# A change to a kernel

A Trainium2 kernel in Tile. Each change is traced through the code before it is run; then its result is given, and at the end why.

## The inputs

From the reference program:

~~~python
D_MODEL = 2048
BATCH = 1
SEQ = 256
DEPTH = 1
HEAD_DIM = 128
N_FOX = 6
N_SB = 6
N_MEM = 4
N_MEM_TOK = 256
D_FF = 5632
CONV_W = 3
BLOCK_Q = 128
N_BRANCH = 3
EPS = 1e-6
FOX_W = N_FOX * HEAD_DIM
SB_W = N_SB * HEAD_DIM
MEM_W = N_MEM * HEAD_DIM
IN_COLS = 3 * FOX_W + N_FOX + 3 * SB_W + MEM_W + N_BRANCH * D_MODEL
kernel_name = 'fox_stickbreak_memory_gated_hybrid'
_drawn_inputs = setup_inputs
def setup_inputs(seed: int = 0) -> dict:
    key = jax.random.key(seed)
    ks = jax.random.split(key, 24)
    f32 = jnp.float32
    nrm = lambda k, shape, fan_in: jax.random.normal(k, shape, f32) * (fan_in ** -0.5)
    gain = lambda k, shape: 1.0 + 0.05 * jax.random.normal(k, shape, f32)
    x = jax.random.normal(ks[0], (BATCH, SEQ, D_MODEL), f32)
    mem = jax.random.normal(ks[1], (BATCH, N_MEM_TOK, D_MODEL), f32)
    b_forget = (jnp.linspace(1.0, 6.0, N_FOX, dtype=f32)[None, :]
                + 0.1 * jax.random.normal(ks[4], (DEPTH, N_FOX), f32))
    return {
        'x': x,
        'mem': mem,
        'g_mix': gain(ks[2], (DEPTH, D_MODEL)),
        'w_in': nrm(ks[3], (DEPTH, D_MODEL, IN_COLS), D_MODEL),
        'b_forget': b_forget,
        'g_q_fox': gain(ks[5], (DEPTH, HEAD_DIM)),
        'g_k_fox': gain(ks[6], (DEPTH, HEAD_DIM)),
        'g_mem': gain(ks[7], (DEPTH, D_MODEL)),
        'w_mem_kv': nrm(ks[8], (DEPTH, D_MODEL, 2 * MEM_W), D_MODEL),
        'g_q_mem': gain(ks[9], (DEPTH, HEAD_DIM)),
        'g_k_mem': gain(ks[10], (DEPTH, HEAD_DIM)),
        'w_br_fox': nrm(ks[11], (DEPTH, FOX_W, D_MODEL), FOX_W),
        'w_br_sb': nrm(ks[12], (DEPTH, SB_W, D_MODEL), SB_W),
        'w_br_mem': nrm(ks[13], (DEPTH, MEM_W, D_MODEL), MEM_W),
        'b_gate': 0.01 * jax.random.normal(ks[14], (DEPTH, N_BRANCH, D_MODEL), f32),
        'w_out': nrm(ks[15], (DEPTH, D_MODEL, D_MODEL), D_MODEL),
        'g_ffn': gain(ks[16], (DEPTH, D_MODEL)),
        'w_up': nrm(ks[17], (DEPTH, D_MODEL, 2 * D_FF), D_MODEL),
        'conv_w': nrm(ks[18], (DEPTH, CONV_W, 2 * D_FF), CONV_W),
        'conv_b': 0.01 * jax.random.normal(ks[19], (DEPTH, 2 * D_FF), f32),
        'w_down': nrm(ks[20], (DEPTH, D_FF, D_MODEL), D_FF),
    }
def setup_inputs(seed=0):
    import zlib
    import numpy as np
    out = dict(_drawn_inputs(seed))
    spreads = {}
    factors = {'g_q_fox': 6.513,
     'g_k_fox': 7.273,
     'g_mem': 8.0,
     'g_q_mem': 8.0,
     'g_k_mem': 8.0,
     'b_gate': 8.0,
     'conv_b': 29.339,
     'g_ffn': 5.923}
    for name, (base, spread) in spreads.items():
        noise = np.random.default_rng([zlib.crc32(name.encode()), seed]).standard_normal(out[name].shape)
        drawn = base * np.exp(spread * noise) if base else spread * noise
        out[name] = __import__('jax').numpy.asarray(drawn.astype(out[name].dtype))
    for name, factor in factors.items():
        out[name] = (out[name] * factor).astype(out[name].dtype)
    return out
~~~

## The kernel

This version passes the check below.

~~~python
from collections import deque
from contextlib import ExitStack
import concourse.bass as bass
import concourse.tile as tile
from concourse import mybir
from concourse.masks import make_identity
from concourse._compat import with_exitstack
F32 = mybir.dt.float32
F32R = mybir.dt.float32r
AF = mybir.ActivationFunctionType
ALU = mybir.AluOpType
AX = mybir.AxisListType
P = 128
S = 256
NT = S // P
D = 2048
KT = D // P
HD = 128
N_FOX, N_SB, N_MEM = 6, 6, 4
FOX_W, SB_W, MEM_W = N_FOX * HD, N_SB * HD, N_MEM * HD
D_FF = 5632
FT = D_FF // P
EPS = 1e-6
SCALE = HD ** -0.5
NEG = -3.0e38
C_LOGIT = 3 * FOX_W
C_SB = C_LOGIT + N_FOX
C_MQ = C_SB + 3 * SB_W
C_GATE = C_MQ + MEM_W
PIECE = 1024
WBUFS = 4
SBUFS = 3
BLOCKS = 15
WINDOW = 2
@with_exitstack
def hybrid_block(
    ctx: ExitStack,
    tc: tile.TileContext,
    x: bass.AP,
    mem: bass.AP,
    g_mix: bass.AP,
    w_in: bass.AP,
    b_forget: bass.AP,
    g_q_fox: bass.AP,
    g_k_fox: bass.AP,
    g_mem: bass.AP,
    w_mem_kv: bass.AP,
    g_q_mem: bass.AP,
    g_k_mem: bass.AP,
    w_br_fox: bass.AP,
    w_br_sb: bass.AP,
    w_br_mem: bass.AP,
    b_gate: bass.AP,
    w_out: bass.AP,
    g_ffn: bass.AP,
    w_up: bass.AP,
    conv_w: bass.AP,
    conv_b: bass.AP,
    w_down: bass.AP,
    out: bass.AP,
):
    nc = tc.nc
    nc.scalar.preload_act_table_set("natural_log_exp_and_others")
    cst = ctx.enter_context(tc.tile_pool(name="cst", bufs=1))
    wp = ctx.enter_context(tc.tile_pool(name="wp", bufs=WBUFS))
    xt_pool = ctx.enter_context(tc.tile_pool(name="xt_pool", bufs=1))
    sm = ctx.enter_context(tc.tile_pool(name="sm", bufs=4))
    pp = ctx.enter_context(tc.tile_pool(name="pp", bufs=8, space=bass.MemoryType.PSUM))
    def bank(name):
        return pp.tile([P, 512], F32, tag="bank", name=name)
    waiting, active = deque(), []
    def later(gen):
        waiting.append(gen)
    def tick():
        while waiting and len(active) < WINDOW:
            active.append([waiting.popleft(), 0])
        for a in list(active):
            if a[1] > 0:
                a[1] -= 1
                continue
            try:
                a[1] = next(a[0]) or 0
            except StopIteration:
                active.remove(a)
    issued = set()
    def until(*names):
        while not issued.issuperset(names):
            yield
    def finish():
        while waiting or active:
            tick()
    def piece(src, a, n, name):
        raw = wp.tile([P, PIECE], F32, tag="raw", name=f"raw_{name}")
        hi = wp.tile([P, PIECE], F32R, tag="hi", bufs=SBUFS, name=f"hi_{name}")
        lo = wp.tile([P, PIECE], F32R, tag="lo", bufs=SBUFS, name=f"lo_{name}")
        m = a * n
        nc.sync.dma_start(raw[:, :m].rearrange("p (a n) -> p a n", a=a), src)
        nc.scalar.copy(hi[:, :m], raw[:, :m])
        nc.vector.tensor_tensor(lo[:, :m], raw[:, :m], hi[:, :m].bitcast(F32), ALU.subtract)
        return (
            hi[:, :m].rearrange("p (a n) -> p a n", a=a),
            lo[:, :m].rearrange("p (a n) -> p a n", a=a),
        )
    def product(x_of, w, nk, n0, n, name, before=None, first_step=2):
        ps = [bank(f"{name}_{t}") for t in range(NT)]
        wv = w.rearrange("(k p) n -> p k n", p=P)
        k = 0
        while k < nk:
            a = min(first_step if k < 2 else 2, nk - k)
            wh, wl = piece(wv[:, k : k + a, n0 : n0 + n], a, n, f"{name}_{k}")
            if before is not None:
                before(k)
            for j in range(a):
                first, last = k + j == 0, k + j == nk - 1
                xk = x_of(k + j)
                for t in range(NT):
                    xh = xk[:, t * P : (t + 1) * P]
                    xl = xk[:, S + t * P : S + (t + 1) * P]
                    o = ps[t][:, :n]
                    nc.tensor.matmul(o, lhsT=xh, rhs=wh[:, j, :], start=first, stop=False)
                    nc.tensor.matmul(o, lhsT=xl, rhs=wh[:, j, :], start=False, stop=False)
                    nc.tensor.matmul(o, lhsT=xh, rhs=wl[:, j, :], start=False, stop=last)
            tick()
            k += a
        return ps
    def split_to(dst, src, g=None):
        if g is None:
            nc.scalar.copy(dst[:, :S], src)
            nc.vector.tensor_tensor(dst[:, S:], src, dst[:, :S].bitcast(F32), ALU.subtract)
        else:
            nc.scalar.activation(dst[:, :S], src, AF.Copy, scale=g)
            nc.vector.scalar_tensor_tensor(
                dst[:, S:], src, g, dst[:, :S].bitcast(F32), ALU.mult, ALU.subtract
            )
    def transposed(dst, src, g, k, name):
        ps = bank(f"{name}_{k}")
        for j in range(2):
            for t in range(NT):
                nc.tensor.transpose(
                    ps[:, j * S + t * P : j * S + (t + 1) * P], src[:, t, (k + j) * P : (k + j + 1) * P], ident
                )
        for j in range(2):
            split_to(dst[:, k + j, :], ps[:, j * S : (j + 1) * S], g(k + j))
    ident = cst.tile([P, P], F32, name="ident")
    make_identity(nc, ident)
    xres = cst.tile([P, NT, D], F32, name="xres")
    xv = x[0].rearrange("(t p) d -> p t d", p=P)
    mv = mem[0].rearrange("(t p) d -> p t d", p=P)
    memres = xt_pool.tile([P, NT, D], F32, tag="xt", name="memres")
    def load_rows(q, srcs, name):
        n = sum(r for _, r in srcs)
        rows = cst.tile([n, P], F32, name=f"rows_{name}")
        at_row = 0
        for src, r in srcs:
            q.dma_start(rows[at_row : at_row + r, :], src)
            at_row += r
        return rows
    def to_columns(rows, dst, name):
        n = rows.shape[0]
        ps = bank(f"cols_{name}")
        nc.tensor.transpose(ps[:, :n], rows, ident[:n, :n])
        nc.vector.tensor_copy(dst, ps[:, :n])
    tiles_of = lambda g: g.rearrange("(k p) -> k p", p=P)
    def mem_piece(k):
        nc.sync.dma_start(memres[:, :, k * P : (k + 2) * P], mv[:, :, k * P : (k + 2) * P])
    rows_mem = load_rows(nc.scalar, [(tiles_of(g_mem[0]), KT)], "mem")
    mem_piece(0)
    rows_mix = load_rows(
        nc.scalar,
        [(tiles_of(g_mix[0]), KT), (tiles_of(g_ffn[0]), KT)] + [(g, 1) for g in (g_q_fox, g_k_fox, g_q_mem, g_k_mem)],
        "mix",
    )
    bfor = cst.tile([P, N_FOX], F32, name="bfor")
    nc.scalar.dma_start(bfor, b_forget[0].partition_broadcast(P))
    taps_rows = [load_rows(nc.scalar, [(tiles_of(r), 2 * FT)], f"taps{j}")
                 for j, r in enumerate((conv_w[0, 0], conv_w[0, 1], conv_w[0, 2], conv_b[0]))]
    ones = cst.tile([P, P], F32, name="ones")
    nc.gpsimd.memset(ones, 1.0)
    upto = cst.tile([P, P], F32, name="upto")
    nc.gpsimd.affine_select(
        upto, ones, pattern=[[1, P]], compare_op=ALU.is_ge, fill=0.0, base=0, channel_multiplier=-1
    )
    after = cst.tile([P, P], F32, name="after")
    nc.gpsimd.affine_select(
        after, ones, pattern=[[-1, P]], compare_op=ALU.is_gt, fill=0.0, base=0, channel_multiplier=1
    )
    qscale = cst.tile([P, 1], F32, name="qscale")
    nc.vector.memset(qscale, SCALE)
    gmem_c = cst.tile([P, KT], F32, name="gmem_c")
    to_columns(rows_mem, gmem_c, "mem")
    gmix_c = cst.tile([P, 2 * KT + 4], F32, name="gmix_c")
    gmem = lambda k: gmem_c[:, k : k + 1]
    gmix = lambda k: gmix_c[:, k : k + 1]
    gffn = lambda k: gmix_c[:, KT + k : KT + k + 1]
    gh = cst.tile([P, 4], F32, name="gh")
    taps = cst.tile([P, 4, 2 * FT], F32, name="taps")
    def constants():
        to_columns(rows_mix, gmix_c, "mix")
        for c, s in enumerate((SCALE, 1.0, SCALE, 1.0)):
            nc.vector.tensor_scalar_mul(gh[:, c : c + 1], gmix_c[:, 2 * KT + c : 2 * KT + c + 1], s)
        yield
        for j in range(4):
            to_columns(taps_rows[j], taps[:, j], f"taps{j}")
            yield
    def rsqrt_mean(dst, ss, n, count, name):
        a = sm.tile([P, 16], F32, tag="nwa", name=f"nwa_{name}")
        t = sm.tile([P, 16], F32, tag="nwt", name=f"nwt_{name}")
        y = sm.tile([P, 16], F32, tag="nwy", name=f"nwy_{name}")
        a, t, y = a[:, :n], t[:, :n], y[:, :n]
        nc.vector.tensor_scalar(a, ss, 1.0 / count, EPS, ALU.mult, ALU.add)
        nc.scalar.activation(t, a, AF.Ln)
        nc.scalar.activation(y, t, AF.Exp, scale=-0.5)
        nc.vector.tensor_tensor(t, y, y, ALU.mult)
        nc.vector.scalar_tensor_tensor(t, t, -0.5, a, ALU.mult, ALU.mult)
        nc.vector.scalar_tensor_tensor(dst, t, 1.5, y, ALU.add, ALU.mult)
    def square_part(ss, src, n, name):
        for t in range(NT):
            junk = sm.tile([P, 512], F32, tag="junk", bufs=2, name=f"junk_{name}_{t}_{n}")
            nc.scalar.activation(
                junk, src[:, t, n * 512 : (n + 1) * 512], AF.Square, accum_out=ss[:, t, n : n + 1]
            )
    def row_rstd(dst, ss, name):
        tot = sm.tile([P, NT], F32, tag="tot", name=f"tot_{name}")
        nc.vector.tensor_reduce(tot, ss, AX.X, ALU.add)
        rsqrt_mean(dst, tot, NT, D, name)
    rstd = cst.tile([P, NT], F32, name="rstd")
    rstd_m = cst.tile([P, NT], F32, name="rstd_m")
    rstd_f = cst.tile([P, NT], F32, name="rstd_f")
    ssm = cst.tile([P, NT, 4], F32, name="ssm")
    ssx = cst.tile([P, NT, 4], F32, name="ssx")
    ssf = cst.tile([P, NT, 4], F32, name="ssf")
    mix = ctx.enter_context(ExitStack())
    op = mix.enter_context(tc.tile_pool(name="op", bufs=1))
    bp = mix.enter_context(tc.tile_pool(name="bp", bufs=BLOCKS))
    gp = mix.enter_context(tc.tile_pool(name="gp", bufs=3))
    def block(name, dt=F32):
        return bp.tile([P, 1024], dt, tag="blk", name=name)
    def heads_of(b):
        return b.rearrange("p (h s) -> p h s", h=4)
    def rows_of(b):
        return b.rearrange("p (t n) -> p t n", t=NT)
    def plain_heads(ps, rs, name):
        y = rows_of(block(f"y_{name}"))
        for t in range(NT):
            nc.scalar.activation(y[:, t], ps[t], AF.Copy, scale=rs[:, t : t + 1])
        return y
    def norm_heads(ps, rs, name):
        y = plain_heads(ps, rs, name)
        ss = sm.tile([P, NT * 4], F32, tag="hss", name=f"hss_{name}")
        for t in range(NT):
            sq = sm.tile([P, 512], F32, tag="junk", bufs=2, name=f"sq_{name}_{t}")
            nc.scalar.activation(sq, y[:, t], AF.Square)
            nc.vector.tensor_reduce(
                ss[:, t * 4 : (t + 1) * 4], sq.rearrange("p (h d) -> p h d", h=4), AX.X, ALU.add
            )
        r = sm.tile([P, NT * 4], F32, tag="hr", name=f"hr_{name}")
        rsqrt_mean(r, ss, NT * 4, HD, name)
        for t in range(NT):
            yt = y[:, t].rearrange("p (h d) -> p h d", h=4)
            nc.vector.tensor_tensor(
                yt, yt, r[:, t * 4 : (t + 1) * 4].unsqueeze(2).to_broadcast([P, 4, HD]), ALU.mult
            )
        return y
    def heads_T(y, dst, gs, delay, name):
        yield delay
        for pr in range(2):
            ps = bank(f"hT_{name}_{pr}")
            for j in range(2):
                for t in range(NT):
                    h = 2 * pr + j
                    nc.tensor.transpose(
                        ps[:, j * S + t * P : j * S + (t + 1) * P], y[:, t, h * HD : (h + 1) * HD], ident
                    )
            out_v = dst[:, 2 * pr : 2 * pr + 2].rearrange("p h s -> p (h s)")
            if gs[pr] is None:
                nc.vector.tensor_copy(out_v, ps)
            else:
                nc.vector.tensor_scalar(out_v, ps, gs[pr], None, ALU.mult)
            if pr == 0:
                yield
        issued.add(name)
    memT = op.tile([P, KT, 2 * S], F32R, tag="ot", name="memT")
    transposed(memT, memres, gmem, 0, "mT")
    def next_mem(k):
        if k == 0:
            for kk in range(2, KT, 2):
                mem_piece(kk)
        if k % 2 == 0 and k + 2 < KT:
            transposed(memT, memres, gmem, k + 2, "mT")
    def mem_squares():
        for j in range(4):
            yield 1
            square_part(ssm, memres, j, "m")
        row_rstd(rstd_m, ssm, "m")
    later(mem_squares())
    ps = product(lambda k: memT[:, k], w_mem_kv[0], KT, 0, MEM_W, "mk", before=next_mem, first_step=1)
    for j in range(4):
        c = slice(j * 512, (j + 1) * 512)
        nc.sync.dma_start(xres[:, :, c], xv[:, :, c])
    finish()
    kmT = heads_of(block("kmT"))
    y = norm_heads(ps, rstd_m, "mk")
    xT = xt_pool.tile([P, KT, 2 * S], F32R, tag="xt", name="xT")
    def x_parts():
        for k in range(0, KT, 2):
            transposed(xT, xres, gmix, k, "xT")
            yield
        for j in range(4):
            square_part(ssx, xres, j, "x")
            yield
        row_rstd(rstd, ssx, "x")
    later(constants())
    later(heads_T(y, kmT, (gh[:, 3:4], gh[:, 3:4]), 2, "mk"))
    tick()
    later(x_parts())
    ps = product(lambda k: memT[:, k], w_mem_kv[0], KT, MEM_W, MEM_W, "mv")
    vm = rows_of(block("vm"))
    for t in range(NT):
        nc.scalar.activation(vm[:, t], ps[t], AF.Copy, scale=rstd_m[:, t : t + 1])
    proj = lambda n0, n, name: product(lambda k: xT[:, k], w_in[0], KT, n0, n, name)
    oT = op.tile([P, N_FOX + N_SB + N_MEM, 2 * S], F32R, tag="ot", name="oT")
    def softmax_rows(dst, src, name):
        nm = sm.tile([P, 1], F32, tag="nm", name=f"nm_{name}")
        nc.vector.tensor_reduce(nm, src, AX.X, ALU.max, negate=True)
        rs = sm.tile([P, 1], F32, tag="rs", name=f"rs_{name}")
        nc.scalar.activation(dst, src, AF.Exp, bias=nm, accum_out=rs)
        nc.vector.reciprocal(rs, rs)
        nc.vector.tensor_scalar(dst, dst, rs, None, ALU.mult)
    def weighted(pT, v, h, oh, o):
        c = slice((h % 4) * HD, (h % 4 + 1) * HD)
        vh = v[h // 4]
        nc.tensor.matmul(o[:, :S], lhsT=vh[:, 0, c], rhs=pT[:, :S], start=True, stop=False)
        nc.tensor.matmul(o[:, P:S], lhsT=vh[:, 1, c], rhs=pT[:, S : S + P], start=False, stop=True)
        split_to(oT[:, oh, :], o[:, :S])
    ps = proj(C_MQ, MEM_W, "mq")
    finish()
    qm = heads_of(block("qm"))
    y = norm_heads(ps, rstd, "mq")
    later(heads_T(y, qm, (gh[:, 2:3], gh[:, 2:3]), 2, "mq"))
    def mem_head(h):
        yield from until("mk", "mq")
        b = block(f"sm_{h}")
        s = b[:, : NT * S].rearrange("p (i s) -> p i s", i=NT)
        pT = b[:, NT * S :].rearrange("p (j s) -> p j s", j=NT)
        sp = bank(f"spm_{h}")
        for i in range(NT):
            nc.tensor.matmul(
                sp[:, i * S : (i + 1) * S], lhsT=qm[:, h, i * P : (i + 1) * P], rhs=kmT[:, h], start=True, stop=True
            )
        for i in range(NT):
            softmax_rows(s[:, i], sp[:, i * S : (i + 1) * S], f"m{h}_{i}")
        yield 2
        tp = bank(f"tpm_{h}")
        for i in range(NT):
            for j in range(NT):
                nc.tensor.transpose(tp[:, j * S + i * P : j * S + (i + 1) * P], s[:, i, j * P : (j + 1) * P], ident)
        nc.vector.tensor_copy(b[:, NT * S :], tp)
        yield
        for j in range(NT):
            nc.tensor.matmul(
                sp[:, :S], lhsT=vm[:, j, h * HD : (h + 1) * HD], rhs=pT[:, j], start=j == 0, stop=j == NT - 1
            )
        split_to(oT[:, N_FOX + N_SB + h, :], sp[:, :S])
    qk = [None] * 3
    vf = [None] * 2
    for c in range(3):
        ps = proj(c * 512, 512, f"f{c}")
        qk[c] = heads_of(block(f"qk_fox{c}"))
        y = norm_heads(ps, rstd, f"f{c}")
        gs = [gh[:, 0:1] if 4 * c + 2 * pr < N_FOX else gh[:, 1:2] for pr in range(2)]
        if c == 0:
            for h in range(N_MEM):
                later(mem_head(h))
        later(heads_T(y, qk[c], gs, 2, f"f{c}"))
    ps = proj(1536, 512, "f3")
    vf[0] = rows_of(block("vf0"))
    for t in range(NT):
        nc.scalar.activation(vf[0][:, t], ps[t], AF.Copy, scale=rstd[:, t : t + 1])
    ps = proj(2048, 262, "f4")
    vf[1] = rows_of(block("vf1"))
    fl = cst.tile([P, NT, N_FOX], F32, name="fl")
    for t in range(NT):
        nc.scalar.activation(vf[1][:, t, :256], ps[t][:, :256], AF.Copy, scale=rstd[:, t : t + 1])
        nc.vector.scalar_tensor_tensor(
            fl[:, t], ps[t][:, 256:262], rstd[:, t : t + 1], bfor, ALU.mult, ALU.add
        )
    lf = cst.tile([P, NT, N_FOX], F32, name="lf")
    ab = cst.tile([P, NT, N_FOX], F32, name="ab")
    cq = cst.tile([P, NT, N_FOX], F32, name="cq")
    nc.scalar.activation(ab, fl, AF.Abs)
    nc.scalar.activation(ab, ab, AF.Exp, scale=-1.0)
    nc.scalar.activation(ab, ab, AF.Ln, bias=1.0)
    nc.vector.scalar_tensor_tensor(lf, fl, 0.0, ab, ALU.min, ALU.subtract)
    def running_sums():
        yield 1
        cps = bank("cps")
        nc.tensor.matmul(cps[:, :N_FOX], lhsT=upto, rhs=lf[:, 0], start=True, stop=True)
        nc.tensor.matmul(cps[:, 8 : 8 + N_FOX], lhsT=ones, rhs=lf[:, 0], start=True, stop=False)
        nc.tensor.matmul(cps[:, 8 : 8 + N_FOX], lhsT=upto, rhs=lf[:, 1], start=False, stop=True)
        nc.vector.tensor_copy(cq[:, 0], cps[:, :N_FOX])
        nc.vector.tensor_copy(cq[:, 1], cps[:, 8 : 8 + N_FOX])
        issued.add("sums")
    def fox_head(h):
        yield from until("sums", "f0", "f1", "f2")
        q, k = qk[h // 4][:, h % 4], qk[(N_FOX + h) // 4][:, (N_FOX + h) % 4]
        b = block(f"fx_{h}")
        cb = b[:, :S].rearrange("p (j s) -> p j s", j=NT)
        ck = b[:, S : 2 * S]
        s = (b[:, 2 * S : 2 * S + P], b[:, 2 * S + P : 3 * S + P])
        pT = b[:, : 3 * P]
        nc.vector.tensor_copy(cb, cq[:, :, h : h + 1].to_broadcast([P, NT, P]))
        yield
        A = bank(f"fa_{h}")
        B = bank(f"fb_{h}")
        for j in range(NT):
            nc.tensor.matmul(A[:, j * P : (j + 1) * P], lhsT=cb[:, j], rhs=ident, start=True, stop=True)
        nc.tensor.matmul(B[:, :P], lhsT=q[:, :P], rhs=k[:, :P], start=True, stop=True)
        nc.tensor.matmul(A[:, S:], lhsT=q[:, P:], rhs=k, start=True, stop=True)
        nc.scalar.copy(ck, A[:, :S])
        for i, sp in enumerate((B[:, :P], A[:, S:])):
            nk = (i + 1) * P
            nc.vector.scalar_tensor_tensor(s[i], sp, cq[:, i, h : h + 1], ck[:, :nk], ALU.add, ALU.subtract)
            nc.gpsimd.affine_select(
                s[i][:, nk - P :], s[i][:, nk - P :], pattern=[[-1, P]], compare_op=ALU.is_ge,
                fill=NEG, base=0, channel_multiplier=1,
            )
            softmax_rows(s[i], s[i], f"f{h}_{i}")
        yield 2
        tp = B[:, P:]
        nc.tensor.transpose(tp[:, :P], s[0], ident)
        nc.tensor.transpose(tp[:, P : 2 * P], s[1][:, :P], ident)
        nc.tensor.transpose(tp[:, 2 * P :], s[1][:, P:], ident)
        nc.vector.tensor_copy(pT, tp)
        yield
        weighted(pT, vf, h, h, A)
    later(running_sums())
    for h in range(N_FOX):
        later(fox_head(h))
    qs = [None] * 3
    vs = [None] * 2
    for c in range(3):
        ps = proj(C_SB + c * 512, 512, f"s{c}")
        qs[c] = heads_of(block(f"qk_sb{c}"))
        y = plain_heads(ps, rstd, f"s{c}")
        gs = [qscale if 4 * c + 2 * pr < N_SB else None for pr in range(2)]
        later(heads_T(y, qs[c], gs, 0, f"s{c}"))
    ps = proj(C_SB + 1536, 512, "s3")
    vs[0] = rows_of(block("vs0"))
    for t in range(NT):
        nc.scalar.activation(vs[0][:, t], ps[t], AF.Copy, scale=rstd[:, t : t + 1])
    ps = proj(C_SB + 2048, 256, "s4")
    vs[1] = rows_of(block("vs1"))
    for t in range(NT):
        nc.scalar.activation(vs[1][:, t, :256], ps[t][:, :256], AF.Copy, scale=rstd[:, t : t + 1])
    W3 = 3 * P
    def diagonal(a):
        for c in (0, S):
            nc.gpsimd.affine_select(
                a[:, c : c + P], a[:, c : c + P], pattern=[[1, P]], compare_op=ALU.is_gt,
                fill=0.0, base=0, channel_multiplier=-1,
            )
    def sb_head(h):
        yield from until("s0", "s1", "s2")
        q, k = qs[h // 4][:, h % 4], qs[(N_SB + h) // 4][:, (N_SB + h) % 4]
        b = block(f"sb_{h}")
        lb, l1 = b[:, :W3], b[:, W3 : 2 * W3]
        Z = bank(f"z_{h}")
        z = Z[:, :W3]
        nc.tensor.matmul(z[:, :S], lhsT=k[:, :P], rhs=q, start=True, stop=True)
        nc.tensor.matmul(z[:, S:], lhsT=k[:, P:], rhs=q[:, P:], start=True, stop=True)
        nc.scalar.activation(lb, z, AF.Abs)
        nc.scalar.activation(lb, lb, AF.Exp, scale=-1.0)
        nc.scalar.activation(lb, lb, AF.Ln, bias=1.0)
        nc.vector.scalar_tensor_tensor(lb, z, 0.0, lb, ALU.min, ALU.subtract)
        nc.vector.tensor_tensor(l1, lb, z, ALU.subtract)
        diagonal(l1)
        yield 2
        r = bank(f"r_{h}")
        nc.tensor.matmul(r[:, :S], lhsT=after, rhs=l1[:, :S], start=True, stop=False)
        nc.tensor.matmul(r[:, P:S], lhsT=ones, rhs=l1[:, S:], start=False, stop=True)
        nc.tensor.matmul(r[:, S:W3], lhsT=after, rhs=l1[:, S:], start=True, stop=True)
        nc.vector.tensor_tensor(lb, lb, r[:, :W3], ALU.add)
        nc.scalar.activation(lb, lb, AF.Exp)
        diagonal(lb)
        yield 1
        weighted(lb, vs, h, N_FOX + h, Z)
    for h in range(N_SB):
        later(sb_head(h))
    mT = [None] * (KT // 2)
    branches = ((w_br_fox, 0, N_FOX, 0), (w_br_mem, N_FOX + N_SB, N_MEM, 2), (w_br_sb, N_FOX, N_SB, 1))
    def merged_T(acc, n):
        yield 1
        for pr in range(2):
            m = block(f"mT_{n}_{pr}", F32R).rearrange("p (j s) -> p j s", j=2)
            tp = bank(f"mt_{n}_{pr}")
            for j in range(2):
                for t in range(NT):
                    c = (2 * pr + j) * P
                    nc.tensor.transpose(tp[:, j * S + t * P : j * S + (t + 1) * P], acc[:, t, c : c + P], ident)
            for j in range(2):
                split_to(m[:, j], tp[:, j * S : (j + 1) * S])
            mT[2 * n + pr] = m
            yield
    for n in range(4):
        n0 = n * 512
        gate = []
        for b in range(3):
            bg = gp.tile([P, 512], F32, tag="bg", name=f"bg_{n}_{b}")
            nc.sync.dma_start(bg, b_gate[0, b, n0 : n0 + 512].partition_broadcast(P))
            ps = proj(C_GATE + b * D + n0, 512, f"g{n}_{b}")
            g = rows_of(block(f"g_{n}_{b}"))
            for t in range(NT):
                nc.vector.scalar_tensor_tensor(g[:, t], ps[t], rstd[:, t : t + 1], bg, ALU.mult, ALU.add)
            if n > 0:
                nc.scalar.activation(g, g, AF.Sigmoid)
            gate.append(g)
        if n == 0:
            finish()
            for g in gate:
                nc.scalar.activation(g, g, AF.Sigmoid)
        acc = rows_of(block(f"acc_{n}"))
        for i, (w, k0, nk, b) in enumerate(branches):
            ps = product(lambda k: oT[:, k0 + k], w[0], nk, n0, 512, f"b{n}_{b}")
            for t in range(NT):
                g = gate[b]
                if i == 0:
                    nc.vector.tensor_tensor(acc[:, t], g[:, t], ps[t], ALU.mult)
                else:
                    nc.vector.tensor_tensor(g[:, t], g[:, t], ps[t], ALU.mult)
                    nc.vector.tensor_tensor(acc[:, t], acc[:, t], g[:, t], ALU.add)
        later(merged_T(acc, n))
    hT = xt_pool.tile([P, KT, 2 * S], F32R, tag="xt", name="hT")
    rb = cst.tile([P, NT, P], F32, name="rb")
    rbc = cst.tile([P, S], F32, name="rbc")
    def hidden_T(n):
        yield
        transposed(hT, xres, gffn, 4 * n, "hT")
        transposed(hT, xres, gffn, 4 * n + 2, "hT")
        square_part(ssf, xres, n, "f")
        yield
        if n == 3:
            row_rstd(rstd_f, ssf, "f")
            nc.vector.tensor_copy(rb, rstd_f.unsqueeze(2).to_broadcast([P, NT, P]))
            yield 2
            rp = bank("rp")
            for t in range(NT):
                nc.tensor.matmul(rp[:, t * P : (t + 1) * P], lhsT=rb[:, t], rhs=ident, start=True, stop=True)
            nc.vector.tensor_copy(rbc, rp[:, :S])
    for n in range(4):
        c = slice(n * 512, (n + 1) * 512)
        ps = product(lambda k: mT[k // 2][:, k % 2], w_out[0], KT, n * 512, 512, f"o{n}")
        for t in range(NT):
            nc.vector.tensor_tensor(xres[:, t, c], xres[:, t, c], ps[t], ALU.add)
        later(hidden_T(n))
    mix.close()
    ff = ctx.enter_context(tc.tile_pool(name="ff", bufs=2))
    aT = ff.tile([P, FT, 2 * S], F32R, bufs=1, name="aT")
    upv = w_up[0].rearrange("(k p) n -> p k n", p=P)
    pads = []
    def padded():
        for i in range(2):
            u = ff.tile([P, S + 2], F32, bufs=1, name=f"u_{i}")
            nc.vector.memset(u[:, 0:2], 0.0)
            pads.append(u)
    ys = {}
    def conv(ps, f, s):
        if not pads:
            padded()
        ct = s * FT + f
        cr = ff.tile([P, S], F32, tag="cr", bufs=2, name=f"cr_{f}_{s}")
        nc.scalar.copy(cr, ps[:, S:])
        u = pads[f % 2]
        nc.vector.tensor_tensor(cr, cr, ps[:, :S], ALU.add)
        nc.vector.tensor_tensor(u[:, 2:], cr, rbc, ALU.mult)
        y = ff.tile([P, S], F32, tag="y", bufs=6, name=f"y_{f}_{s}")
        tap = lambda j: taps[:, j, ct : ct + 1]
        nc.scalar.activation(y, u[:, 2:], AF.Identity, scale=tap(2), bias=tap(3))
        nc.vector.scalar_tensor_tensor(y, u[:, 1 : S + 1], tap(1), y, ALU.mult, ALU.add)
        nc.vector.scalar_tensor_tensor(y, u[:, 0:S], tap(0), y, ALU.mult, ALU.add)
        if s == 0:
            nc.scalar.activation(y, y, AF.Silu)
            ys[f] = y
        else:
            g = ys.pop(f)
            nc.vector.tensor_tensor(g, g, y, ALU.mult)
            split_to(aT[:, f, :], g)
        return
        yield
    for f0 in range(0, FT, 4):
        for s in range(2):
            ps = [bank(f"u{f0 + i}_{s}") for i in range(4)]
            c0 = s * D_FF + f0 * P
            for k in range(0, KT, 2):
                hi, lo = piece(upv[:, k : k + 2, c0 : c0 + 512], 2, 512, f"u{f0}_{s}_{k}")
                for j in range(2):
                    first, last = k + j == 0, k + j == KT - 1
                    for i in range(4):
                        c = slice(i * P, (i + 1) * P)
                        nc.tensor.matmul(ps[i], lhsT=hi[:, j, c], rhs=hT[:, k + j, :], start=first, stop=False)
                        nc.tensor.matmul(
                            ps[i][:, :S], lhsT=lo[:, j, c], rhs=hT[:, k + j, :S], start=False, stop=last
                        )
                tick()
            for i in range(4):
                later(conv(ps[i], f0 + i, s))
    ov = out[0].rearrange("(t p) d -> p t d", p=P)
    for n in range(4):
        c = slice(n * 512, (n + 1) * 512)
        ps = product(lambda k: aT[:, k], w_down[0], FT, n * 512, 512, f"d{n}")
        for t in range(NT):
            o = sm.tile([P, 512], F32, tag="junk", bufs=2, name=f"o_{n}_{t}")
            nc.vector.tensor_tensor(o, xres[:, t, c], ps[t], ALU.add)
            nc.scalar.dma_start(ov[:, t, c], o)
_INS = [
    'x', 'mem', 'g_mix', 'w_in', 'b_forget', 'g_q_fox', 'g_k_fox', 'g_mem', 'w_mem_kv', 'g_q_mem', 'g_k_mem',
    'w_br_fox', 'w_br_sb', 'w_br_mem', 'b_gate', 'w_out', 'g_ffn', 'w_up', 'conv_w', 'conv_b', 'w_down',
]
_OUTS = [((1, 256, 2048), 'float32')]
def kernel(**inputs):
    import numpy as _np
    import concourse.bacc as _bacc
    import concourse.tile as _tile
    from concourse import mybir as _mybir
    from concourse.bass_utils import run_bass_kernel_spmd as _run
    nc = _bacc.Bacc("TRN2", target_bir_lowering=False, num_devices=1)
    arrays, args = {}, []
    for name in _INS:
        a = _np.ascontiguousarray(inputs[name])
        arrays[f"in_{name}_dram"] = a
        args.append(nc.dram_tensor(f"in_{name}_dram", a.shape, _mybir.dt.from_np(a.dtype), kind="ExternalInput").ap())
    for i, (shape, dtype) in enumerate(_OUTS):
        dt = _mybir.dt.from_np(_np.dtype(dtype))
        args.append(nc.dram_tensor(f"out_{i}_dram", shape, dt, kind="ExternalOutput").ap())
    with _tile.TileContext(nc) as tc:
        hybrid_block(tc, *args)
    r = _run(nc, [arrays], core_ids=[0])
    got = tuple(r.results[0][f"out_{i}_dram"] for i in range(len(_OUTS)))
    return got[0]
~~~

## The check

Each version is built for the chip and then run in the instruction-level simulator with its race detector on. The run must end, and the outputs must be finite and agree with the reference within bounds. A version can fail by a data race, a semaphore race, a deadlock, NaN or inf, wrong values, a read of memory that it has not written, or a refusal by the build. The simulator fills memory that was never written with NaN and refuses most reads of bytes that still belong to an earlier tile. Tile gives a tile its slot at its first write; tiles of one tag take their slots in the order in which the code first writes them, while other ready work may be reordered; a deadlock over slots is found when the kernel is built. The race detector takes semaphore waits and drains, with what follows from them, as order. Queue order serves between TensorE's matmuls and transposes, except in the row-tile case below; on another engine it does not order a compute instruction's write after an earlier compute instruction's read, whatever the distance. It also counts as data races, when nothing orders them, two engines on one PSUM bank and 32-partition quadrant, reads included; two matmuls from different row tiles of one tiling mode into one bank and quadrant; and two Pool instructions in which different Q7 cores both read or both write the same 16 partitions, the cores being counted from each operand's start partition. A wait on an engine's compute instruction covers its earlier compute instructions. Most reads of SBUF or PSUM bytes last written under another tensor's name are refused, padding included.

## Change 1, to the kernel above

~~~diff
--- before.py
+++ after.py
@@ -29,8 +29,9 @@
 C_GATE = C_MQ + MEM_W
 PIECE = 1024
 WBUFS = 4
-SBUFS = 3
-BLOCKS = 15
+SBUFS = 4
+PINNED = 3
+BLOCKS = 14
 WINDOW = 2
 @with_exitstack
 def hybrid_block(
@@ -89,14 +90,18 @@
     def finish():
         while waiting or active:
             tick()
+    pinned = [True]
+    def pin(ins):
+        if pinned[0]:
+            tc.keep_in_program_order(ins)
     def piece(src, a, n, name):
         raw = wp.tile([P, PIECE], F32, tag="raw", name=f"raw_{name}")
         hi = wp.tile([P, PIECE], F32R, tag="hi", bufs=SBUFS, name=f"hi_{name}")
         lo = wp.tile([P, PIECE], F32R, tag="lo", bufs=SBUFS, name=f"lo_{name}")
         m = a * n
         nc.sync.dma_start(raw[:, :m].rearrange("p (a n) -> p a n", a=a), src)
-        nc.scalar.copy(hi[:, :m], raw[:, :m])
-        nc.vector.tensor_tensor(lo[:, :m], raw[:, :m], hi[:, :m].bitcast(F32), ALU.subtract)
+        pin(nc.scalar.copy(hi[:, :m], raw[:, :m]))
+        pin(nc.vector.tensor_tensor(lo[:, :m], raw[:, :m], hi[:, :m].bitcast(F32), ALU.subtract))
         return (
             hi[:, :m].rearrange("p (a n) -> p a n", a=a),
             lo[:, :m].rearrange("p (a n) -> p a n", a=a),
@@ -110,16 +115,18 @@
             wh, wl = piece(wv[:, k : k + a, n0 : n0 + n], a, n, f"{name}_{k}")
             if before is not None:
                 before(k)
-            for j in range(a):
+            order = [(j, t) for j in range(a) for t in range(NT)]
+            if k + a == nk:
+                order.sort(key=lambda jt: jt[1])
+            for j, t in order:
                 first, last = k + j == 0, k + j == nk - 1
                 xk = x_of(k + j)
-                for t in range(NT):
-                    xh = xk[:, t * P : (t + 1) * P]
-                    xl = xk[:, S + t * P : S + (t + 1) * P]
-                    o = ps[t][:, :n]
-                    nc.tensor.matmul(o, lhsT=xh, rhs=wh[:, j, :], start=first, stop=False)
-                    nc.tensor.matmul(o, lhsT=xl, rhs=wh[:, j, :], start=False, stop=False)
-                    nc.tensor.matmul(o, lhsT=xh, rhs=wl[:, j, :], start=False, stop=last)
+                xh = xk[:, t * P : (t + 1) * P]
+                xl = xk[:, S + t * P : S + (t + 1) * P]
+                o = ps[t][:, :n]
+                nc.tensor.matmul(o, lhsT=xh, rhs=wh[:, j, :], start=first, stop=False)
+                nc.tensor.matmul(o, lhsT=xl, rhs=wh[:, j, :], start=False, stop=False)
+                nc.tensor.matmul(o, lhsT=xh, rhs=wl[:, j, :], start=False, stop=last)
             tick()
             k += a
         return ps
@@ -128,9 +135,11 @@
             nc.scalar.copy(dst[:, :S], src)
             nc.vector.tensor_tensor(dst[:, S:], src, dst[:, :S].bitcast(F32), ALU.subtract)
         else:
-            nc.scalar.activation(dst[:, :S], src, AF.Copy, scale=g)
-            nc.vector.scalar_tensor_tensor(
-                dst[:, S:], src, g, dst[:, :S].bitcast(F32), ALU.mult, ALU.subtract
+            pin(nc.scalar.activation(dst[:, :S], src, AF.Copy, scale=g))
+            pin(
+                nc.vector.scalar_tensor_tensor(
+                    dst[:, S:], src, g, dst[:, :S].bitcast(F32), ALU.mult, ALU.subtract
+                )
             )
     def transposed(dst, src, g, k, name):
         ps = bank(f"{name}_{k}")
@@ -159,21 +168,13 @@
         n = rows.shape[0]
         ps = bank(f"cols_{name}")
         nc.tensor.transpose(ps[:, :n], rows, ident[:n, :n])
-        nc.vector.tensor_copy(dst, ps[:, :n])
+        pin(nc.vector.tensor_copy(dst, ps[:, :n]))
     tiles_of = lambda g: g.rearrange("(k p) -> k p", p=P)
     def mem_piece(k):
         nc.sync.dma_start(memres[:, :, k * P : (k + 2) * P], mv[:, :, k * P : (k + 2) * P])
     rows_mem = load_rows(nc.scalar, [(tiles_of(g_mem[0]), KT)], "mem")
     mem_piece(0)
-    rows_mix = load_rows(
-        nc.scalar,
-        [(tiles_of(g_mix[0]), KT), (tiles_of(g_ffn[0]), KT)] + [(g, 1) for g in (g_q_fox, g_k_fox, g_q_mem, g_k_mem)],
-        "mix",
-    )
     bfor = cst.tile([P, N_FOX], F32, name="bfor")
-    nc.scalar.dma_start(bfor, b_forget[0].partition_broadcast(P))
-    taps_rows = [load_rows(nc.scalar, [(tiles_of(r), 2 * FT)], f"taps{j}")
-                 for j, r in enumerate((conv_w[0, 0], conv_w[0, 1], conv_w[0, 2], conv_b[0]))]
     ones = cst.tile([P, P], F32, name="ones")
     nc.gpsimd.memset(ones, 1.0)
     upto = cst.tile([P, P], F32, name="upto")
@@ -195,12 +196,24 @@
     gh = cst.tile([P, 4], F32, name="gh")
     taps = cst.tile([P, 4, 2 * FT], F32, name="taps")
     def constants():
+        yield 4
+        rows_mix = load_rows(
+            nc.sync,
+            [(tiles_of(g_mix[0]), KT), (tiles_of(g_ffn[0]), KT)]
+            + [(g, 1) for g in (g_q_fox, g_k_fox, g_q_mem, g_k_mem)],
+            "mix",
+        )
+        nc.sync.dma_start(bfor, b_forget[0].partition_broadcast(P))
+        taps_rows = block("taps_rows")[: 2 * FT, : 4 * P].rearrange("c (j p) -> c j p", p=P)
+        nc.sync.dma_start(taps_rows[:, :3], conv_w[0].rearrange("j (c p) -> c j p", p=P))
+        nc.sync.dma_start(taps_rows[:, 3], tiles_of(conv_b[0]))
+        yield 2
         to_columns(rows_mix, gmix_c, "mix")
         for c, s in enumerate((SCALE, 1.0, SCALE, 1.0)):
             nc.vector.tensor_scalar_mul(gh[:, c : c + 1], gmix_c[:, 2 * KT + c : 2 * KT + c + 1], s)
         yield
         for j in range(4):
-            to_columns(taps_rows[j], taps[:, j], f"taps{j}")
+            to_columns(taps_rows[:, j], taps[:, j], f"taps{j}")
             yield
     def rsqrt_mean(dst, ss, n, count, name):
         a = sm.tile([P, 16], F32, tag="nwa", name=f"nwa_{name}")
@@ -216,8 +229,10 @@
     def square_part(ss, src, n, name):
         for t in range(NT):
             junk = sm.tile([P, 512], F32, tag="junk", bufs=2, name=f"junk_{name}_{t}_{n}")
-            nc.scalar.activation(
-                junk, src[:, t, n * 512 : (n + 1) * 512], AF.Square, accum_out=ss[:, t, n : n + 1]
+            tc.keep_in_program_order(
+                nc.scalar.activation(
+                    junk, src[:, t, n * 512 : (n + 1) * 512], AF.Square, accum_out=ss[:, t, n : n + 1]
+                )
             )
     def row_rstd(dst, ss, name):
         tot = sm.tile([P, NT], F32, tag="tot", name=f"tot_{name}")
@@ -280,43 +295,69 @@
                 yield
         issued.add(name)
     memT = op.tile([P, KT, 2 * S], F32R, tag="ot", name="memT")
-    transposed(memT, memres, gmem, 0, "mT")
-    def next_mem(k):
-        if k == 0:
-            for kk in range(2, KT, 2):
-                mem_piece(kk)
-        if k % 2 == 0 and k + 2 < KT:
-            transposed(memT, memres, gmem, k + 2, "mT")
-    def mem_squares():
-        for j in range(4):
-            yield 1
-            square_part(ssm, memres, j, "m")
-        row_rstd(rstd_m, ssm, "m")
-    later(mem_squares())
-    ps = product(lambda k: memT[:, k], w_mem_kv[0], KT, 0, MEM_W, "mk", before=next_mem, first_step=1)
-    for j in range(4):
-        c = slice(j * 512, (j + 1) * 512)
-        nc.sync.dma_start(xres[:, :, c], xv[:, :, c])
-    finish()
-    kmT = heads_of(block("kmT"))
-    y = norm_heads(ps, rstd_m, "mk")
-    xT = xt_pool.tile([P, KT, 2 * S], F32R, tag="xt", name="xT")
-    def x_parts():
-        for k in range(0, KT, 2):
-            transposed(xT, xres, gmix, k, "xT")
-            yield
+    xT = None
+    def x_piece(k):
+        nc.sync.dma_start(xres[:, :, k * P : (k + 2) * P], xv[:, :, k * P : (k + 2) * P])
+    def x_squares():
         for j in range(4):
             square_part(ssx, xres, j, "x")
             yield
         row_rstd(rstd, ssx, "x")
-    later(constants())
-    later(heads_T(y, kmT, (gh[:, 3:4], gh[:, 3:4]), 2, "mk"))
-    tick()
-    later(x_parts())
-    ps = product(lambda k: memT[:, k], w_mem_kv[0], KT, MEM_W, MEM_W, "mv")
+    kv = [[bank(f"kv_{c}_{t}") for t in range(NT)] for c in range(2)]
+    kvw = w_mem_kv[0].rearrange("(k p) n -> p k n", p=P)
+    def kv_part(k, c, wh, wl):
+        for t in range(NT):
+            xh, xl = memT[:, k, t * P : (t + 1) * P], memT[:, k, S + t * P : S + (t + 1) * P]
+            o = kv[c][t]
+            nc.tensor.matmul(o, lhsT=xh, rhs=wh, start=k == 0, stop=False)
+            nc.tensor.matmul(o, lhsT=xl, rhs=wh, start=False, stop=False)
+            nc.tensor.matmul(o, lhsT=xh, rhs=wl, start=False, stop=k == KT - 1)
+    for k in range(KT):
+        if k == 0:
+            halves = []
+            for c in range(2):
+                halves.append(piece(kvw[:, :1, c * 512 : (c + 1) * 512], 1, 512, f"kv0_{c}"))
+                if c == 0:
+                    transposed(memT, memres, gmem, 0, "mT")
+                    mem_piece(2)
+        else:
+            wh, wl = piece(kvw[:, k : k + 1, :], 1, 1024, f"kv{k}")
+            halves = [(wh[:, :, c * 512 : (c + 1) * 512], wl[:, :, c * 512 : (c + 1) * 512]) for c in range(2)]
+        pinned[0] = k < PINNED
+        if k == 0:
+            kv_part(k, 0, halves[0][0][:, 0], halves[0][1][:, 0])
+        if k == 1:
+            for kk in (4, 6):
+                mem_piece(kk)
+        if 2 <= k < 6:
+            mem_piece(2 * k + 4)
+        if k == 3:
+            later(constants())
+        if 5 <= k < 9:
+            square_part(ssm, memres, k - 5, "m")
+        if k >= 6:
+            if k < 14:
+                x_piece(2 * (k - 6))
+        if k < 7:
+            transposed(memT, memres, gmem, 2 * k + 2, "mT")
+        if k == 9:
+            row_rstd(rstd_m, ssm, "m")
+            xT = xt_pool.tile([P, KT, 2 * S], F32R, tag="xt", name="xT")
+        if k >= 9:
+            transposed(xT, xres, gmix, 2 * (k - 9), "xT")
+        for c in range(1 if k == 0 else 0, 2):
+            kv_part(k, c, halves[c][0][:, 0], halves[c][1][:, 0])
+        tick()
+    transposed(xT, xres, gmix, 14, "xT")
+    while waiting or active:
+        tick()
+    kmT = heads_of(block("kmT"))
+    y = norm_heads(kv[0], rstd_m, "mk")
     vm = rows_of(block("vm"))
     for t in range(NT):
-        nc.scalar.activation(vm[:, t], ps[t], AF.Copy, scale=rstd_m[:, t : t + 1])
+        nc.scalar.activation(vm[:, t], kv[1][t], AF.Copy, scale=rstd_m[:, t : t + 1])
+    later(x_squares())
+    later(heads_T(y, kmT, (gh[:, 3:4], gh[:, 3:4]), 2, "mk"))
     proj = lambda n0, n, name: product(lambda k: xT[:, k], w_in[0], KT, n0, n, name)
     oT = op.tile([P, N_FOX + N_SB + N_MEM, 2 * S], F32R, tag="ot", name="oT")
     def softmax_rows(dst, src, name):
@@ -413,7 +454,7 @@
         A = bank(f"fa_{h}")
         B = bank(f"fb_{h}")
         for j in range(NT):
-            nc.tensor.matmul(A[:, j * P : (j + 1) * P], lhsT=cb[:, j], rhs=ident, start=True, stop=True)
+            nc.tensor.transpose(A[:, j * P : (j + 1) * P], cb[:, j], ident)
         nc.tensor.matmul(B[:, :P], lhsT=q[:, :P], rhs=k[:, :P], start=True, stop=True)
         nc.tensor.matmul(A[:, S:], lhsT=q[:, P:], rhs=k, start=True, stop=True)
         nc.scalar.copy(ck, A[:, :S])
@@ -544,7 +585,7 @@
             yield 2
             rp = bank("rp")
             for t in range(NT):
-                nc.tensor.matmul(rp[:, t * P : (t + 1) * P], lhsT=rb[:, t], rhs=ident, start=True, stop=True)
+                nc.tensor.transpose(rp[:, t * P : (t + 1) * P], rb[:, t], ident)
             nc.vector.tensor_copy(rbc, rp[:, :S])
     for n in range(4):
         c = slice(n * 512, (n + 1) * 512)
@@ -609,8 +650,12 @@
         ps = product(lambda k: aT[:, k], w_down[0], FT, n * 512, 512, f"d{n}")
         for t in range(NT):
             o = sm.tile([P, 512], F32, tag="junk", bufs=2, name=f"o_{n}_{t}")
-            nc.vector.tensor_tensor(o, xres[:, t, c], ps[t], ALU.add)
-            nc.scalar.dma_start(ov[:, t, c], o)
+            parts = 2 if n == 3 and t == NT - 1 else 1
+            for i in range(parts):
+                w = 512 // parts
+                oc, xc = slice(i * w, (i + 1) * w), slice(n * 512 + i * w, n * 512 + (i + 1) * w)
+                nc.vector.tensor_tensor(o[:, oc], xres[:, t, xc], ps[t][:, oc], ALU.add)
+                nc.scalar.dma_start(ov[:, t, xc], o[:, oc])
 _INS = [
     'x', 'mem', 'g_mix', 'w_in', 'b_forget', 'g_q_fox', 'g_k_fox', 'g_mem', 'w_mem_kv', 'g_q_mem', 'g_k_mem',
     'w_br_fox', 'w_br_sb', 'w_br_mem', 'b_gate', 'w_out', 'g_ffn', 'w_up', 'conv_w', 'conv_b', 'w_down',
~~~

### Trace

1. The hunks, in order.
 - Constants: `SBUFS` 3 to 4 (tags `hi`, `lo`, 4 KiB a slot), `BLOCKS` 15 to 14 (tag `blk`), new `PINNED`.
 - `pin`: wraps the split instructions in `piece`, `split_to` with a gain, and `to_columns`.
 - `product`: the last chunk is issued in `t` order.
 - Setup: the loads of `rows_mix`, `bfor` and the tap rows move from the start into `constants`, onto `nc.sync`; the tap rows now use one `blk` tile.
 - `constants`: gains `yield 4` and `yield 2`.
 - `square_part`: its activation is kept in program order.
 - `kv`: the two memory products become one `for k in range(KT)` loop over four `kv` banks, with all but the last of the `xT` transposes inside it.
 - `fox_head` and `hidden_T`: identity matmuls become transposes into `A` and `rp`.
 - Output: the last store is cut in two.

2. SBUF space. `wp` is 4 × 4096 × 3 = 49152. `xt` is 16 × 512 × 4 = 32768. `cst`, rounded to 32 bytes a tile, is 23680 (`xres` 16384, six 512-byte tiles, `taps` 1408, `rb` and `rbc` 2048, small tiles the rest). `sm` is 5504.
 During `mix`: `op` 32768, `bp` 14 × 4096 = 57344 and `gp` 6144 bring the total to 207360.
 During `ff`: `aT` 90112, pads 2112, `cr` 2048 and `y` 6144 make 100416, and the total is 211520. The Trainium skill's SBUF page gives about 208 KiB usable. About 1.3 KiB remains, thin but inside.

3. `product` order. For `k + a == nk`, `order.sort(key=lambda jt: jt[1])` is stable, so for each `t` the pairs run j=0 then j=1. With nk=16 the last chunk is k=14: (14,t=0), (15,t=0), (14,t=1), (15,t=1). `last` is true only for k+j=15, which comes last for each bank. `first` is true only at k+j=0 and each `ps[t]` is its own bank, so no accumulation group loses its start flag.

4. `memT` in the kv loop. `mem_piece(0)` precedes the loop; at k=0 the body runs `transposed(..., 0)` and `mem_piece(2)`, then `kv_part(0, 0)`, then `transposed(..., 2)`. At k=1 pieces 4 and 6 are loaded and columns 4, 5 transposed. At k=2..5 `mem_piece(2 * k + 4)` loads 8, 10, 12, 14; at k=6 `transposed` takes 14. Each `2 * k + 2` piece is loaded before its transpose, and `memT[:, k]` is written before `kv_part(k)`: at k=6, column 6 was written at k=2. `square_part(ssm, memres, k - 5)` at k=5..8 follows all pieces. `gmem_c` is filled before the loop by `to_columns(rows_mem, gmem_c, "mem")`. This part closes.

5. `xT` and its slot. It shares tag `xt`, `bufs=1`, with `memres`. The last `memres` reads are the k=6 transpose and the k=8 square. `xT` is created at k=9 and `row_rstd(rstd_m, ...)` reads only `ssm`, so no read of `memres` comes after `xT`'s first write. `xres` pieces: `x_piece(2 * (k - 6))` at k=6..13 covers 0..14, and `transposed(xT, xres, gmix, 2 * (k - 9))` at k=9 needs piece 0, loaded at k=6. The data side closes.

6. The gain side of that transpose: who has written `gmix_c` at k=9? `transposed` ends with `split_to(dst[:, k + j, :], ..., g(k + j))`, and `split_to` issues `nc.scalar.activation(dst[:, :S], src, AF.Copy, scale=g)` with `g = gmix_c[:, k : k + 1]`. The Vector split reads `g` as well. The only write of `gmix_c` is `to_columns(rows_mix, gmix_c, "mix")` inside `constants`, after both new yields.

7. Ticks by hand. `later(constants())` runs at k=3; the loop holds one `tick()`, at the end of each k, and neither `piece` nor `transposed` ticks.
 - k=3: the generator is activated with count 0 and stepped at once; `yield 4` sets the count to 4.
 - k=4, 5, 6, 7: the count goes 3, 2, 1, 0, each with `continue`.
 - k=8: stepped; the loads of `rows_mix`, `bfor` and the tap rows are issued, and `yield 2` sets 2.
 - k=9, 10: the count goes 1, 0.
 - k=11: stepped; `to_columns(rows_mix, gmix_c, "mix")` is issued at the end of that trip.
 - k=12..15: the four tap transposes.

8. Could another path write `gmix_c` earlier? `mem_squares` and its ticks are gone, and nothing else is in `waiting` during the loop, so neither the window nor another generator changes the count. `finish()` and the `while waiting or active` loop come after. `to_columns` for `gmix_c` occurs once. So the reads at k=9 (columns 0, 1), k=10 (2, 3) and k=11 (4, 5) are all traced before the first write. Only the k=12 reads and later ones follow it.

9. Can the scheduler put this right by reordering? Dependencies follow the order in which the code issues accesses: a write issued after a read is a write-after-read, so the k=11 copy waits for the earlier readers. It never becomes their producer. The tile also gets its slot only at its first write, so at k=9 `gmix_c` has no written bytes at all. In the earlier kernel `constants` was queued, and `tick()` called, before `later(x_parts())`, and its first step filled `gmix_c` at once. That order is gone.

10. Remaining places. `taps_rows` is [88, 4, 128] within one block; both DMAs write it under that name, and `ident[:88, :88]` matches. `gh` is first read through `heads_T` after the drain loop. `bfor` is loaded at k=8 and read at `f4`. `rstd` is written by `x_squares`, which `finish()` drains before `norm_heads(ps, rstd, "mq")`.

11. Transposes in `fox_head`: `cb[:, j]` is [128,128] fp32 in SBUF and the output is fp32 in bank `A`. They overwrite, and the later group `A[:, S:]` starts with `start=True`; nothing accumulates across them. `rp` is alike. The output halves write 256 columns each and cover 512. These close.

12. `blk` with 14 slots: late in the merge, at n=3, four earlier `mT`, `acc_2`, two more `mT`, three gates and `acc_3` make 11. The stretch where fox heads, `qk_sb` and gates meet is tighter and is not fully counted here. What `keep_in_program_order` does beyond its name is not in the printed lines.

13. Weighing. The read of `gmix_c` two trips before its first write holds on every schedule, since trace order fixes it. It is met early, in the first `xT` split. Block pressure and the thin SBUF margin are only possible faults. The expected failure is a read of memory that has not been written; a NaN, or a scheduling cycle over a tile with no slot, is a lesser possibility for the same fault.

Verdict before the run: it reads memory that it has not written, or goes out of bounds (chance of passing: 3 in 100).

### Result

The version read memory that it had not written, or went out of bounds.

~~~text
RuntimeError: Attempt to read data for sbuf tensor gmix_c_94 (id: 16) accessed memory that's uninitialized
~~~

## Trying a fix

Steps 6 to 8 found this fault: `gmix_c_94` in the message is the `gmix_c` whose k=9 to 11 readers precede its first write. A repair must issue that `to_columns` by the end of k=8; shortening `yield 4` keeps the late `nc.sync` loads and the interleaved transposes.

~~~diff
--- before.py
+++ after.py
@@ -197,5 +197,5 @@
     taps = cst.tile([P, 4, 2 * FT], F32, name="taps")
     def constants():
-        yield 4
+        yield 1
         rows_mix = load_rows(
             nc.sync,
~~~

Queued at k=3, `constants` issues its loads at the end of k=5 and, after `yield 2`, writes `gmix_c` at the end of k=8, before the k=9 transpose. The tap columns follow at k=9 to 12. No tile is added, so the space total stays. Slot pressure with 14 blocks and the unseen behaviour of `keep_in_program_order` could hide a second fault, but the counts leave room. Chance of passing: 86 in 100.

The patched version passed the check.

The run confirms the new write order; the patched version was not run on a chip. The patch cures the fault and keeps the change, giving up only three trips of the loads' delay, k=8 to k=5. "must issue that `to_columns` by the end of k=8" is too strict: a write within k=9 before `transposed` would serve. "the counts leave room" lacks a full count in step 12.

## Why change 1 failed

The check refuses this read before any write, and the order in which the code issues the accesses fixes which write a read can use. Before the change, `later(constants())` and a `tick()` preceded `later(x_parts())`, so the gain was written first. It is no mere checker objection: by the code a chip would scale `xT` by leftover bytes (not run), and the later write cannot serve earlier reads.

The trace in hindsight. The forecast was right. Step 7 decided it, with step 8. The recounts agree: 207360 and 211520 bytes, 11 blocks in step 12, and in the failing version the four tap transposes at k=12 to 15. Step 12 left the tight `blk` stretch uncounted and `keep_in_program_order` unseen. The patched version keeps `BLOCKS = 14`, the space margin and those calls, so neither doubt fails the check. Step 13's NaN or scheduling cycle did not occur. No certain second fault was named.

To carry over. When a load and its write move into a generator stepped once per loop trip, count the trips its yields use and compare the write's trip with the first trip that reads the tile. Where both fall on one trip, their order within it decides: a `tick()` at its end comes too late.
